# A change to a kernel

A Trainium2 kernel in raw Bass. Each change is traced through the code before it is run; then its result is given, and at the end why.

## The inputs

From the reference program:

~~~python
D_MODEL = 1024
BATCH = 1
SEQ = 256
DEPTH = 2
N_HEADS = 16
HEAD_DIM = D_MODEL // N_HEADS
MOBA_BLOCK = 256
MOBA_TOPK = 3
Q_CHUNK = 32
ROPE_THETA = 10000.0
RWKV_HEAD = 64
RWKV_HEADS = D_MODEL // RWKV_HEAD
DECAY_LORA = 64
AAA_LORA = 64
GATE_LORA = 128
LNX_EPS = 64e-5
D_FF = ((8 * D_MODEL // 3 + 127) // 128) * 128
CONV_WIDTH = 3
N_MIXERS = 2
N_ATTN_LAYERS = (DEPTH + N_MIXERS - 1) // N_MIXERS
N_RWKV_LAYERS = DEPTH // N_MIXERS
RMS_EPS = 1e-6
_first_inputs = first_inputs
_narrow_inputs = first_inputs
CHUNK = 64
Q_BLOCK = 128
MEM_LEN = 256
ROPE_THETA_2 = 500000.0
LN_EPS = 1e-5
DEEPNORM_ALPHA = (2.0 * DEPTH) ** 0.25
DEEPNORM_BETA = (8.0 * DEPTH) ** -0.25
DIFF_HEADS = 8
DIFF_HEAD_DIM = 64
DIFF_ROPE_DIM = DIFF_HEAD_DIM // 4
MLA_HEADS = 8
MLA_Q_RANK = 256
MLA_KV_RANK = 256
MLA_ROPE_DIM = 32
MLA_NOPE_DIM = 96
MLA_V_DIM = 128
IDX_HEADS = 16
IDX_DIM = 64
IDX_ROPE_DIM = IDX_DIM // 4
IDX_TOPK_MAX = 256
MEM_HEADS = 4
N_GROUPS = 4
EXPERTS_PER_GROUP = 4
def setup_inputs(seed=0):
    out = dict(first_inputs(seed))
    for name, value in second_inputs(seed + 1).items():
        if name != "x":
            out[name + "_2"] = value
    return out
def setup_inputs(seed=0):
    import zlib
    import numpy as np
    out = dict(_drawn_inputs(seed))
    spreads = {}
    factors = {'a_lambda_2': 8.0,
     'a_subln_g_2': 8.0,
     'b_q_norm_g_2': 8.0,
     'b_kv_norm_g_2': 8.0,
     'moe_b_group_2': 8.0,
     'moe_b_expert_2': 8.0}
    for name, (base, spread) in spreads.items():
        noise = np.random.default_rng([zlib.crc32(name.encode()), seed]).standard_normal(out[name].shape)
        drawn = base * np.exp(spread * noise) if base else spread * noise
        out[name] = jnp.asarray(drawn.astype(out[name].dtype))
    for name, factor in factors.items():
        out[name] = (out[name] * factor).astype(out[name].dtype)
    return out
~~~

## The kernel

This version passes the check below. Parts that the changes do not touch are left out, as marked.

~~~python
import math
from collections import namedtuple
from contextlib import ExitStack, contextmanager, nullcontext
import numpy as np
import concourse.bass as bass
from concourse import mybir
F32 = mybir.dt.float32
F32R = mybir.dt.float32r
I32 = mybir.dt.int32
ALU = mybir.AluOpType
ACT = mybir.ActivationFunctionType
AX = mybir.AxisListType.X
P = 128
SEQ = 256
D = 1024
T = SEQ // P
KD = D // P
COLS = 512
F_FF = ((8 * D // 3 + 127) // 128) * 128
FT = F_FF // P
# ... lines 21 to 31 left out
HEADS, HD = 16, 64
ALPHA = 4.0 ** 0.25
LN_EPS, RMS_EPS, LNX_EPS = 1e-5, 1e-6, 64e-5
# ... lines 35 to 43 left out
BLK = 2048
# ... lines 45 to 49 left out
    COL[_n] = _at
    _at += _w
# ... lines 52 to 58 stand in the diff
    def up(self, step=1, runs=1):
        self.count += step * runs
        return self.sem
    def at(self, n):
        return self.base + n
def build_program(nc, d, out):
    with ExitStack() as ctx:
        def sb(name, shape, dt=F32):
            return ctx.enter_context(nc.sbuf_tensor(name, shape, dt))
        ring = sb("ring", [P, SLOTS, UNIT])
        h = sb("h", [P, T, D])
        xT = sb("xT", [P, KD, SEQ])
        rows = sb("rows", [P, 2, D])
        ident = sb("ident", [P, P])
# ... lines 73 to 77 left out
        stat = sb("stat", [P, 128])
# ... lines 79 to 84 left out
        def open_part():
            space = ExitStack()
# ... lines 87 to 101 left out
        def bank(b):
            return ps[:, b, :]
        def blk(i):
            return span(i, i + 1)
        def fill(pe, n, b=7, x=None):
            x = ident[:] if x is None else x
            wide = x.rearrange("p (o f) -> p o f", o=1).broadcast_to([P, 2, P])
            for _ in range(n):
                pe.matmul(bank(b)[:, 0:2 * P].rearrange("p (o f) -> p o f", o=2), x, wide, start=True, stop=True, skip_group_check=True)
        def tok(i):
            return blk(i).rearrange("p (t f) -> p t f", t=T)
        def fm(i):
            return blk(i).rearrange("p (k s) -> p k s", k=KD)
        def col(name, i, n=1):
            return cols[:, COL[name] + i:COL[name] + i + n]
        signals = {}
        def sig(name):
            if name not in signals:
                signals[name] = Signal(ctx.enter_context(nc.semaphore(name)))
            return signals[name]
        end, running, open_block = {}, [], ExitStack()
# ... lines 123 to 133 left out
        def until(s, n=None):
            return s.sem, s.count if n is None else s.at(n)
        def link(eng, name, ins, step=1):
            s = sig(name)
            ins.then_inc(s.up(step), step)
            eng.wait_ge(s.sem, s.count)
# ... lines 140 to 174 left out
        def stream(block, n, ahead=None):
            first = pos["issued"]
# ... lines 177 to 189 left out
        def unit_done(j, signal):
            release[j] = signal.sem, signal.count
        def next_unit(n=1):
            pos["unit"] += n
            return pos["unit"] - n
        bn, mv = stat[:, 8:32].rearrange("p (t c s) -> p t c s", t=T, c=2), stat[:, 32:36].rearrange("p (t s) -> p t s", t=T)
# ... lines 196 to 201 stand in the diff
            row_stats(dve, t, c).then_inc(sig("dve_step").up(), 1)
        def scale_rows_by_parts(dve):
            rows_in = sig("rows_loaded")
            for bias in unscaled:
                dve.wait_ge(rows_in.sem, rows_in.base)
                for t in range(T):
                    link(dve, "dve_step", dve.tensor_tensor(h[:, t, :], h[:, t, :], rows[:, 0, :], ALU.mult))
# ... lines 209 to 211 left out
                        link(dve, "dve_step", dve.tensor_tensor(h[:, t, :], h[:, t, :], rows[:, 1, :], ALU.add))
# ... lines 213 to 217 left out
        ms, std, rstd, shift, warm = stat[:, 2:4], stat[:, 4:6], stat[:, 6:8], stat[:, 36:38], stat[:, 38:39]
# ... lines 219 to 221 left out
        def mean_squares(dve, x, first):
            if first:
                for t in range(T):
                    dve.wait_ge(sig(f"x_loaded{t}").sem, 16)
# ... lines 226 to 228 left out
            else:
                dve.wait_ge(*until(sig("dve_step")))
# ... lines 231 to 233 left out
            ms_ready = sig("mean_square")
            if x == "ln":
                dve.tensor_scalar(ms, var, LN_EPS, None, ALU.add).then_inc(ms_ready.up(), 1)
            else:
                link(dve, "dve_step", dve.tensor_tensor(ms, mean, mean, ALU.mult))
# ... lines 239 to 246 stand in the diff
            dve.wait_ge(root.sem, root.at(1))
            if norm.kind == "ln":
                link(dve, "dve_step", dve.reciprocal(rstd, std))
                dve.scalar_tensor_tensor(shift, mean, -1.0, rstd, ALU.mult, ALU.mult).then_inc(inv_ready.up(), 1)
            else:
                dve.reciprocal(rstd, std).then_inc(inv_ready.up(), 1)
                dve.wait_ge(inv_ready.sem, inv_ready.at(1))
            first, second = row_halves()
            for t, c in ((0, first), (0, second), (1, second)):
                if norm.kind == "ln":
                    ins = dve.tensor_scalar(h[:, t, c], h[:, t, c], mean[:, t:t + 1], rstd[:, t:t + 1], ALU.subtract, ALU.mult)
                else:
                    ins = dve.tensor_scalar(norm.src[:, t, c], h[:, t, c], rstd[:, t:t + 1], None, ALU.mult)
# ... lines 260 to 265 stand in the diff
            act.activation(std, ms, ACT.Sqrt).then_inc(root.up(), 1)
            act.wait_ge(inv_ready.sem, inv_ready.at(1))
            for c in row_halves()[:1]:
                if norm.kind == "ln":
                    ins = act.activation(h[:, 1, c], h[:, 1, c], ACT.Identity, bias=shift[:, 1:2], scale=rstd[:, 1:2])
                else:
                    ins = act.activation(norm.src[:, 1, c], h[:, 1, c], ACT.Copy, scale=rstd[:, 1:2])
                ins.then_inc(ready.up(), 1)
        def norm_pe(pe, norm, place, after):
            ready, tp = [sig("normed_dve"), sig("normed_act")], sig("transposed")
            for k in range(KD):
                for t in range(T):
                    if norm.kind != "rows" and k % 4 == 0:
                        done = ready[0] if t == 0 or k else ready[1]
                        pe.wait_ge(done.sem, done.at(1 if k == 0 else 2 + t))
                    if norm.kind == "rows" and t == 0:
                        for x in {0: ("early_rows", "act"), 2: ("rows", "dve")}.get(k, ()):
                            pe.wait_ge(*end[x])
                    ins = pe.transpose(place(k)[:, t * P:(t + 1) * P], norm.src[:, t, k * P:(k + 1) * P], ident[:])
                if k in after:
                    ins.then_inc(tp.up(after[k]), after[k])
# ... lines 287 to 292 stand in the diff
            return k + 1 if k < 4 else KD
        def gain_of(norm, k):
            return norm.gain if norm.gain.shape[-1] == 1 else norm.gain[:, k:k + 1]
        def from_rows(x, scale=None):
            return Norm("rows", scale, None, x, False)
        def norm_x_act(act, norm, xs, k):
            tp, made, high, split = sig("transposed"), sig("x_made"), sig("x_high"), sig("x_split")
            if norm.kind == "ln":
                for m in ((0, 1) if k == 0 else (k + 1,)):
                    if m < KD:
                        act.wait_ge(tp.sem, tp.at(split_turned(m)))
                        act.activation(xT[:, m, :], split_place(m), ACT.Identity, bias=norm.bias[:, m:m + 1], scale=norm.gain[:, m:m + 1]).then_inc(made.up(), 1)
                act.wait_ge(made.sem, made.at(k + 1))
                act.copy(xs[0][:, k, :], xT[:, k, :]).then_inc(high.up(), 1)
                return
            if norm.kind == "turned":
                used = sig("chunk_used")
                if k == 0:
                    act.wait_ge(*end["turned_rows"])
# ... lines 312 to 314 left out
                act.copy(xs[0][:, k, :], turned_place(k)).then_inc(high.up(), 1)
                return
            act.wait_ge(tp.sem, tp.at(split_turned(k)))
            if k >= 6:
                act.wait_ge(split.sem, split.at(k - 1))
            if norm.gain is None:
                act.copy(xs[0][:, k, :], split_place(k)).then_inc(high.up(), 1)
            else:
                act.activation(xs[0][:, k, :], split_place(k), ACT.Copy, scale=gain_of(norm, k)).then_inc(high.up(), 1)
        def norm_x_dve(dve, norm, xs, k):
# ... lines 325 to 328 left out
            elif norm.gain is None:
                ins = dve.tensor_tensor(xs[1][:, k, :], (turned_place if norm.kind == "turned" else split_place)(k), xs[0][:, k, :].bitcast(F32), ALU.subtract)
            else:
                ins = dve.scalar_tensor_tensor(xs[1][:, k, :], split_place(k), gain_of(norm, k), xs[0][:, k, :].bitcast(F32), ALU.mult, ALU.subtract)
            ins.then_inc(split.up(), 1)
# ... lines 334 to 350 stand in the diff
                        else:
                            act.activation(xT[:, k, :], place(k), ACT.Identity, bias=bias[:, k:k + 1], scale=gain[:, k:k + 1]).then_inc(from_act.up(), 1)
# ... lines 353 to 372 stand in the diff
            with new_block() as block:
                ms_ready, root, inv_ready, rows_in, done = sig("mean_square"), sig("row_root"), sig("inverse_ready"), sig("rows_loaded"), sig("rows_done")
                centred = sig("centred")
                @block.scalar
                def _(act):
                    act.wait_ge(ms_ready.sem, ms_ready.at(1))
                    act.activation(std, ms, ACT.Sqrt).then_inc(root.up(), 1)
                @block.vector
                def _(dve):
                    mean_squares(dve, "ln", False)
                    dve.wait_ge(rows_in.sem, rows_in.base)
                    dve.wait_ge(*end["act"])
                    dve.scalar_tensor_tensor(h[:, 0, :], h[:, 0, :], mean[:, 0:1], rows[:, 0, :], ALU.subtract, ALU.mult).then_inc(centred.up(), 1)
                    dve.wait_ge(root.sem, root.at(1))
                    dve.reciprocal(rstd, std).then_inc(inv_ready.up(), 1)
                    dve.wait_ge(centred.sem, centred.at(1))
                    dve.wait_ge(inv_ready.sem, inv_ready.at(1))
                    dve.scalar_tensor_tensor(h[:, 0, :], h[:, 0, :], rstd[:, 0:1], rows[:, 1, :], ALU.mult, ALU.add).then_inc(done.up(), 1)
                    for f, c in enumerate(row_halves()):
                        dve.scalar_tensor_tensor(h[:, 1, c], h[:, 1, c], mean[:, 1:2], rows[:, 0, c], ALU.subtract, ALU.mult).then_inc(centred.up(), 1)
# ... lines 393 to 402 left out
        def transpose_all(pairs, scale=None, late=False):
            with new_block() as block:
                tp, free = sig("transposed"), [sig("act_evacuated"), sig("dve_evacuated")]
# ... lines 406 to 446 left out
            link(dve, "dve_step", dve.tensor_tensor(b[:, :, half:rot], v[:, :, 0:half], wide(sin[:, half:rot]), ALU.mult))
            return dve.tensor_tensor(v, a, b, ALU.add)
        PART = 1024
        def split_act(act, high, x, ready):
            act.copy(high, x).then_inc(ready.up(), 1)
# ... lines 452 to 458 left out
        def split_operands(bufs, width):
            close_part()
            with ExitStack() as space:
                opened[0] += 1
                yield [[space.enter_context(nc.sbuf_tensor(f"{name}_{x}{opened[0]}", shape, F32R))[:] for x in "hl"]
                       for name, shape in (("x", [P, KD, SEQ]), ("w", [P, bufs, width]))]
            open_part()
# ... lines 466 to 472 stand in the diff
                return ring[:, (j0 + q // KD) % SLOTS, (q % KD) * COLS:(q % KD + 1) * COLS]
            def evacuate(evac, q):
# ... lines 475 to 478 left out
            def _(act):
# ... lines 480 to 492 left out
                if "pe" in end and not carry:
                    act.wait_ge(*end["pe"])
# ... lines 495 to 517 left out
            def _(dve):
                def split_weights(q):
                    dve.wait_ge(high.sem, high.at(q + 1))
                    split_dve(dve, ws[1][:, q % BUFS, :], source(q), ws[0][:, q % BUFS, :]).then_inc(split.up(), 1)
# ... lines 522 to 526 left out
                for q in range(n):
                    if norm is not None and q < KD:
                        norm_x_dve(dve, norm, xs, q)
                    elif q < KD and q % 2 == 0 and not kept:
                        dve.wait_ge(x_high.sem, x_high.at(q // 2 + 1))
                        split_dve(dve, xs[1][:, q:q + 2, :], src[:, q:q + 2, :], xs[0][:, q:q + 2, :]).then_inc(x_split.up(), 1)
                    if norm is None or q:
                        split_weights(q)
                    if q % KD == KD - 1:
                        unit_done(j0 + q // KD, split)
# ... lines 537 to 543 stand in the diff
                return
            if norm.kind == "rows":
# ... lines 546 to 553 stand in the diff
                pe.wait_ge(x_split.sem, x_split.at(q + 1))
            elif q < KD and q % 2 == 0 and not kept:
# ... lines 556 to 562 stand in the diff
                used, evac, tail = sig("chunk_used"), sig("act_evacuated"), sig("rows_finished")
                rows_in = sig("rows_loaded")
                @block.tensor
                def _(pe):
# ... lines 567 to 571 left out
                    for q in range(apart):
                        u, k = q // KD, q % KD
                        chunk_ready(pe, q, norm, kept)
                        if (u >= 2 or carry) and k == 0:
                            pe.wait_ge(evac.sem, evac.at(T * (u - 1) + lead))
# ... lines 577 to 585 left out
                    if residual is not None:
                        for t in range(T):
# ... lines 588 to 591 left out
                            last.then_inc(tail.up(), 1)
                        fill(pe, 4)
                rows_free = end.get("dve")
                def load_rows(sp):
                    if row_src:
                        sp.wait_ge(*rows_free)
                    for i, r in enumerate(row_src):
                        sp.dma_start(rows[:, i, :], r.rearrange("(o f) -> o f", o=1).broadcast_to([P, D])).then_inc(rows_in.up(16), 16)
                def act_evac(act, u):
# ... lines 601 to 606 left out
                def dve_evac(dve, u, t):
                    if residual is not None:
                        if u < units - 1:
# ... lines 610 to 616 stand in the diff
                            dve.wait_ge(sig("rotary_loaded").sem, 32)
# ... lines 618 to 624 stand in the diff
                products = until(used)
                def finish(act):
                    act.wait_ge(*products)
                    for t in range(T):
                        act.copy(dest(units - 1, t), bank(T * ((units - 1) % 2) + t)).then_inc(evac.up(), 1)
# ... lines 630 to 635 stand in the diff
                    pe.wait_ge(free.sem, free.at(n + m // 2 - 3))
                for k in range(KD):
                    last = pe.matmul(bank((n + 3 + m // 2) % 4)[:, (m % 2) * SEQ:(m % 2 + 1) * SEQ], w[:, k, m * P:(m + 1) * P],
                                     src[:, k, :], start=(k == 0), stop=(k == KD - 1))
# ... lines 640 to 642 left out
        def project_features(src, dst, units=2, act_aside=None, dve_aside=None, norm=None, operands=None, later=False):
            j0 = next_unit(units)
            with nullcontext(operands) if operands else split_operands(BUFS, COLS) as (xs, ws), new_block() as block:
# ... lines 646 to 658 left out
                def act_evac(act, u):
# ... lines 660 to 685 left out
            def finish(act):
                act.wait_ge(*products)
                for n in range(2):
                    o = dst[:, 4 * (units - 1) + 2 * n:4 * (units - 1) + 2 * n + 2, :]
                    act.copy(o, bank(2 * ((units - 1) % 2) + n).rearrange("p (m s) -> p m s", m=2)).then_inc(evac.up(), 1)
            return finish
        def attention(maps, q, k, v, dv, o, scale, masked, work, diff=False, halves=False):
# ... lines 693 to 702 left out
            with new_block() as block:
# ... lines 704 to 740 left out
                def _(dve):
# ... lines 742 to 744 left out
                    for i in range(maps + MIX):
                        if i < maps:
# ... lines 747 to 750 left out
                            for t in range(T):
                                c = slice(at[t], at[t] + width[t])
                                if masked:
                                    dve.tensor_tensor_reduce(s_sb[:, b, c], bank(s_bank[i % ns])[:, c], mask[:, t, 0:width[t]], -scale, -MASKED, ALU.add, ALU.min,
                                                             accum_out=nmax[:, b, t:t + 1]).then_inc(s_out.up(), 1)
# ... lines 756 to 767 left out
                                link(dve, "dve_step", dve.tensor_scalar(rs[:, b, :], rs[:, b, :], nlam[:], None, ALU.mult))
# ... lines 769 to 850 left out
        def tables_dve(dve):
            def step(ins):
                link(dve, "dve_step", ins)
# ... lines 854 to 894 left out
            for t in range(T):
                for n, (c, s, half) in enumerate([(cosd, sind, DIFF_ROPE // 2), (cosr, sinr, MLA_ROPE // 2)]):
# ... lines 897 to 899 left out
                    dve.tensor_copy(c[:, t, half:2 * half], cs)
                    dve.tensor_scalar(s[:, t, 0:half], sn, -1.0, None, ALU.mult)
# ... lines 902 to 915 stand in the diff
                for u in range(n_units + 1):
                    order += [(u, c) for c in range(4) if u < n_units] + [(u - 1, c) for c in (4, 5) if u]
                number = {x: q for q, x in enumerate(order)}
# ... lines 919 to 927 left out
                with new_block() as block:
                    x_ready, high, split, used = (sig(x) for x in ("x_split", "weights_high", "weights_split", "chunk_used"))
                    biased, conv_ready, act_ready, hid_made, hid_high, hid_ready = (sig(x) for x in ("gate_biased", "conv_ready", "gate_active", "hidden_made", "hidden_high", "hidden_ready"))
                    rows_in, ahead_in, summed = sig("rows_loaded"), sig("ahead_loaded"), sig("rows_finished")
                    def wait_used(eng, u, c):
# ... lines 933 to 941 stand in the diff
                        for u, c in order:
                            pe.wait_ge(split.sem, split.at(number[u, c] + 1))
                            w = [chunk(part, u, c) for part in range(2)]
# ... lines 945 to 960 left out
                        pe.wait_ge(hid_ready.sem, hid_ready.at(n_units))
                        for t in range(T):
                            for n in range(2):
                                for c in (4, 5):
                                    mm = quarter(n_units - 1, c, t, n)
                                mm.then_inc(summed.up(), 1)
                        fill(pe, 4, 0)
                    @block.scalar
                    def _(act):
                        def split_chunk(u, c):
                            q = number[u, c]
                            if c == 0:
                                act.wait_ge(loaded[(j0 + u) % SLOTS].sem, 16 * ((j0 + u) // SLOTS + 1))
# ... lines 974 to 982 stand in the diff
                            act.dma_start(rows[:, n, :], r.rearrange("(o f) -> o f", o=1).broadcast_to([P, D])).then_inc(rows_in.up(16), 16)
                        for u in range(n_units + 1):
                            b = u % 2
                            if u < n_units:
# ... lines 987 to 996 left out
                                for f in range(2):
                                    ft = 2 * u + f
                                    act.activation(conv[:, b, f, :], g[:, f, :], ACT.Identity, bias=col("conv_b", layer * FT + ft),
                                                   scale=col("conv_w", (layer * 3 + 2) * FT + ft)).then_inc(biased.up(), 1)
# ... lines 1001 to 1009 left out
                        if ahead:
                            act.wait_ge(ahead_in.sem, ahead_in.count)
                        load_root(act)
                    @block.vector
                    def _(dve):
# ... lines 1015 to 1022 stand in the diff
                            b = u % 2
                            if u < n_units:
                                for c in range(4):
                                    if (u, c) not in EARLY:
                                        split_chunk(u, c)
# ... lines 1028 to 1042 left out
                            if u < n_units:
                                wait_used(dve, u, 3)
                                dve.wait_ge(act_ready.sem, act_ready.at(u + 1))
# ... lines 1046 to 1057 stand in the diff
            open_part()
        def first_attention():
            project(6, norm=split_norm("rms", col("norm_mix", 0, KD), z=tok(0), first=True), dest=lambda u, t: tok(u // 2)[:, t, (u % 2) * COLS:(u % 2 + 1) * COLS],
                    rotary=lambda u: (8, HD, 0, HD, cos0, sin0, blk(3)) if u < 4 else None)
# ... lines 1062 to 1068 left out
        def rwkv():
            BKs = span(3, 5).rearrange("p (m c w s) -> p m c w s", m=KD, c=NCH, w=2)
            UV = span(6, 8).rearrange("p (c g m v) -> p c g m v", c=NCH, g=2, m=KD)
            gT = fm(9)
# ... lines 1073 to 1080 stand in the diff
            g2, hidden = tails[1][:, 0:1024], tails[1][:, 1024:1792]
            hw, ha, hg = hidden[0:64, 0:256], hidden[0:64, 256:512], hidden[:, 512:768]
            def features(x):
# ... lines 1084 to 1094 left out
            root = mask.rearrange("p t s -> p (t s)")[0:HEADS, 0:SEQ]
# ... lines 1096 to 1103 left out
            W_HID, A_HID, G_HID, W_OUT, A_OUT, G_OUT, K_OUT, R_OUT, V_OUT, LAST = 0, 1, 2, 3, 7, 11, 15, 19, 23, 27
            with new_block() as block:
                mix_ready, mm, evac = [sig(f"mix_ready_{x}") for x in "wagkrv"], sig("product_ready"), sig("act_evacuated")
                c_in, g2_in = sig("small_loaded"), sig("gate_lora_loaded")
                kk_raw, kx_ready, sq, ss_mm, nrm, inv_ready, wide_mm, wide_used = (sig(x) for x in (
                    "kk_ready", "keys_scaled", "squares_ready", "scores_ready", "row_root", "inverse_ready", "spread_ready", "spread_used"))
                rk_ready, bonus_mm, cum_ready, diff_ready = sig("bonus_terms"), sig("transposed"), sig("cumsum_ready"), sig("cumsum_before")
                exp_ready, exp_used = sig("exps_ready"), sig("exps_used")
                @block.vector
# ... lines 1113 to 1126 stand in the diff
                    dve.wait_ge(evac.sem, evac.at(W_OUT + 4))
                    for m in range(KD):
# ... lines 1129 to 1135 left out
                    dve.tensor_tensor(sgm, cum, sgm, ALU.subtract).then_inc(diff_ready.up(), 1)
                    dve.wait_ge(evac.sem, evac.at(K_OUT + 4))
                    for m in range(KD):
                        dve.tensor_scalar(kk[:, m, :], kx[:, m, :], col("k_k", m), None, ALU.mult).then_inc(kk_raw.up(), 1)
# ... lines 1140 to 1143 left out
                    dve.reciprocal(rin, root).then_inc(inv_ready.up(), 1)
# ... lines 1145 to 1172 left out
                    dve.tensor_copy(bonus[:].rearrange("p c m -> p (c m)"), bank(4)[:, 0:NCH * KD]).then_inc(sig("dve_step").up(), 1)
# ... lines 1174 to 1186 left out
                    def up(n, wo, hid):
                        for f in range(4):
                            pe.wait_ge(evac.sem, evac.at(n + f - 3))
                            for m in range(2):
                                c = (2 * f + m) * P
                                last = pe.matmul(bank((n + 3 + f) % 4)[:, m * SEQ:(m + 1) * SEQ], wo[:, c:c + P], hid, start=True, stop=True)
                            last.then_inc(mm.up(), 1)
# ... lines 1194 to 1244 left out
                def _(act):
# ... lines 1246 to 1250 left out
                    def product(n):
# ... lines 1252 to 1255 left out
                    for n, dst, bias in ((W_OUT, sgm, "w0"), (A_OUT, ax, "a0")):
                        for f in range(4):
                            src = product(n + f)
# ... lines 1259 to 1264 left out
                    def copy_values(u):
                        for t in range(T):
                            src = product(V_OUT + 2 * u + t)
# ... lines 1268 to 1309 left out
            VY, NT_BANK, X_BANK, M_BANK, STEP_BANK = 0, 2, 4, 6, 7
# ... lines 1311 to 1336 left out
            with new_block() as block:
# ... lines 1338 to 1534 left out
                        act.wait_ge(sig("mean_square").sem, sig("mean_square").at(c + 1))
# ... lines 1536 to 1539 left out
                def _(dve):
                    def step(ins):
                        link(dve, "dve_step", ins)
# ... lines 1543 to 1593 left out
                    for c in range(NCH):
# ... lines 1595 to 1611 left out
                        dve.tensor_tensor(by_pair(Y), by_pair(Y), by_head(sm), ALU.subtract).then_inc(sig("centred").up(), 1)
# ... lines 1613 to 1619 left out
                        dve.tensor_scalar(stat[:, 16:24], sm, 1.0 / HD, LNX_EPS, ALU.mult, ALU.add).then_inc(sig("mean_square").up(), 1)
# ... lines 1621 to 1627 left out
                        dve.wait_ge(sig("row_root").sem, sig("row_root").at(c + 1))
                        step(dve.reciprocal(stat[:, 48:56], stat[:, 32:40]))
                        step(dve.tensor_tensor(by_pair(Y), by_pair(Y), by_head(stat[:, 48:56]), ALU.mult))
# ... lines 1631 to 1640 stand in the diff
                def _(sp):
                    wait(sp, "u_ready", NCH)
# ... lines 1643 to 1648 stand in the diff
        def final_norm_act(act, q):
            if q == 1:
                ms_ready, root = sig("mean_square"), sig("row_root")
                act.wait_ge(ms_ready.sem, ms_ready.at(1))
                act.activation(std, ms, ACT.Sqrt).then_inc(root.up(), 1)
        def final_norm_dve(dve, q):
            if q == 0:
                mean_squares(dve, "rms", False)
            if q == 2:
                root, rows_in = sig("row_root"), sig("rows_loaded")
                dve.wait_ge(root.sem, root.at(1))
# ... lines 1660 to 1671 left out
        def differential():
# ... lines 1673 to 1679 left out
            with new_block() as block:
                sq, ms, root = sig("squares_ready"), sig("mean_square"), sig("row_root")
# ... lines 1682 to 1699 left out
                    link(dve, "dve_step", dve.tensor_scalar(stat[:, 48:49], col("subln", 0), 1.0 - LAMBDA_INIT, None, ALU.mult))
# ... lines 1701 to 1705 left out
                        dve.tensor_tensor(x, x, r.broadcast_to([P, T, 4, P]), ALU.mult).then_inc(sig("dve_step").up(), 1)
# ... lines 1707 to 1716 left out
        def mixture(layer, gain, shift, store=None):
            row_src = (d["ln_g"][3 * layer + 2], d["ln_b"][3 * layer + 2])
# ... lines 1719 to 1722 left out
            space = ExitStack()
# ... lines 1724 to 1728 left out
            wide = space.enter_context(nc.sbuf_tensor(f"expert_inputs{layer}", [P, 2 * BLK], F32))[:]
# ... lines 1730 to 1738 left out
            bias, rank = w[:, 192:212], w[:, 212:216]
            sel, place = w[:, 224:256].rearrange("p (t g e) -> p t g e", t=T, g=4), w[:, 256:288]
# ... lines 1741 to 1743 left out
            hids = w[:, 1024:1152].rearrange("p (f s) -> p f s", f=2)
            put_w = blk(2)
            xs = [wide[:, b * BLK:(b + 1) * BLK].rearrange("p (k s) -> p k s", k=KD) for b in range(2)]
# ... lines 1747 to 1766 left out
            with new_block() as block:
                got, mm, e_in, e_out = sig("small_loaded"), sig("product_ready"), sig("max_ready"), sig("exps_ready")
                chosen, placed, known, high = sig("experts_chosen"), sig("tokens_placed"), sig("overflow_known"), sig("tokens_high")
                low, from_act, from_dve = sig("tokens_low"), sig("x_from_act"), sig("x_from_dve")
                gu, dn, summed, scaled, rows_in = sig("gate_up_done"), sig("down_done"), sig("experts_summed"), sig("rows_scaled"), sig("rows_loaded")
# ... lines 1772 to 1791 left out
                def at(i, u):
                    return i * EPG + u
# ... lines 1794 to 2055 left out
                    def step(ins):
                        link(dve, "dve_step", ins)
# ... lines 2058 to 2239 left out
                    def step(ins):
                        link(dve, "dve_step", ins)
# ... lines 2242 to 2310 left out
                        dve.tensor_scalar(mask[:, t, 0:hi - lo], left[:, lo:hi], TAKEN / 2, MASKED, ALU.is_gt, ALU.mult).then_inc(sig("dve_step").up(), 1)
# ... lines 2312 to 2503 left out
    before, upto = (s_ < t_).astype(f), (s_ <= t_).astype(f)
# ... lines 2505 to 2552 left out
~~~

## The check

Each version is built for the chip and then run in the instruction-level simulator with its race detector on. The run must end, and the outputs must be finite and agree with the reference within bounds. A version can fail by a data race, a semaphore race, a deadlock, NaN or inf, wrong values, a read of memory that it has not written, or a refusal by the build. The simulator fills memory that was never written with NaN and refuses most reads of bytes that still belong to an earlier tile. The race detector takes semaphore waits and drains, with what follows from them, as order. Queue order serves between TensorE's matmuls and transposes, except in the row-tile case below; on another engine it does not order a compute instruction's write after an earlier compute instruction's read, whatever the distance. It also counts as data races, when nothing orders them, two engines on one PSUM bank and 32-partition quadrant, reads included; two matmuls from different row tiles of one tiling mode into one bank and quadrant; and two Pool instructions in which different Q7 cores both read or both write the same 16 partitions, the cores being counted from each operand's start partition. A wait on an engine's compute instruction covers its earlier compute instructions. Most reads of SBUF or PSUM bytes last written under another tensor's name are refused, padding included.

## Change 1, to the kernel above

~~~diff
--- before.py
+++ after.py
@@ -52,7 +52,7 @@
 N_COLS = _at
 COL["ln_g"], COL["ln_b"] = 0, 6 * KD
 LN_COLS = 2 * 6 * KD
-Norm = namedtuple("Norm", "kind gain bias src first")
+Norm = namedtuple("Norm", "kind gain bias src first finish added busy", defaults=(None, None, ()))
 class Signal:
     def __init__(self, sem):
         self.sem, self.base, self.count = sem, 0, 0
@@ -196,6 +196,12 @@
         unscaled = []
         def row_stats(dve, t, c):
             return dve.bn_stats(bn[:, t, c, :], h[:, t, c * 512:(c + 1) * 512])
+        def add_rows_only(dve, t, c, product):
+            x = h[:, t, c * 512:(c + 1) * 512]
+            dve.tensor_tensor(x, x, product, ALU.add).then_inc(sig("rows_done").up(), 1)
+        def rows_left(order, busy, finish):
+            s = sig("rows_done")
+            end.update(finish=finish, busy=busy, added={x: (s.sem, s.count + n) for x, n in order.items()})
         def add_residual(dve, t, c, scale, product):
             x = h[:, t, c * 512:(c + 1) * 512]
             link(dve, "dve_step", dve.scalar_tensor_tensor(x, x, scale, product, ALU.mult, ALU.add))
@@ -239,8 +245,50 @@
                 dve.scalar_tensor_tensor(ms, ms, RMS_EPS, var, ALU.add, ALU.add).then_inc(ms_ready.up(), 1)
         def row_halves():
             return [slice(f * 512, (f + 1) * 512) for f in range(2)]
+        ss = stat[:, 8:12].rearrange("p (t c) -> p t c", t=T)
+        scaled_ident = blk(2)[:, 0:T * P].rearrange("p (t s) -> p t s", t=T)
+        def rms_act(act, norm, between=None):
+            sq, ms_ready, root = sig("row_stats"), sig("mean_square"), sig("row_root")
+            for t in range(T):
+                for c, f in enumerate(row_halves()):
+                    if not norm.first:
+                        act.wait_ge(*norm.added[t, c])
+                    elif c == 0:
+                        act.wait_ge(sig(f"x_loaded{t}").sem, 16)
+                    act.activation(blk(1)[:, (2 * t + c) * 512:(2 * t + c + 1) * 512], h[:, t, f], ACT.Square, accum_out=ss[:, t, c:c + 1]).then_inc(sq.up(), 1)
+                    if between is not None and t == 0 and c == 0:
+                        between()
+                act.wait_ge(ms_ready.sem, ms_ready.at(t + 1))
+                act.wait_ge(sq.sem, sq.at(2 * t + 2))
+                act.activation(std[:, t:t + 1], ss[:, t, 1:2], ACT.Sqrt, bias=ms[:, t:t + 1], scale=1.0 / D).then_inc(root.up(), 1)
+        def rms_dve(dve, norm, between=None):
+            sq, ms_ready, root, ready = sig("row_stats"), sig("mean_square"), sig("row_root"), sig("normed_dve")
+            for t in range(T):
+                if norm.finish is not None:
+                    norm.finish(dve, t)
+                dve.wait_ge(sq.sem, sq.at(2 * t + 1))
+                dve.tensor_scalar(ms[:, t:t + 1], ss[:, t, 0:1], 1.0 / D, RMS_EPS, ALU.mult, ALU.add).then_inc(ms_ready.up(), 1)
+                if between is not None and t == 0:
+                    between()
+                dve.wait_ge(root.sem, root.at(t + 1))
+                link(dve, "dve_step", dve.reciprocal(rstd[:, t:t + 1], std[:, t:t + 1]))
+                dve.tensor_scalar(scaled_ident[:, t, :], ident[:], rstd[:, t:t + 1], None, ALU.mult).then_inc(ready.up(), 1)
+        def rms_pe(pe, norm, place, bank_of, after):
+            ready, tp = sig("normed_dve"), sig("transposed")
+            late = [k for k in range(KD) if bank_of(k) in norm.busy]
+            for t in range(T):
+                pe.wait_ge(ready.sem, ready.at(t + 1))
+                for n, k in enumerate([k for k in range(KD) if k not in late] + late if t == 0 else range(KD)):
+                    if t == 0 and late and k == late[0]:
+                        pe.wait_ge(*norm.added[1, 1])
+                    ins = pe.matmul(place(k)[:, t * P:(t + 1) * P], h[:, t, k * P:(k + 1) * P], scaled_ident[:, t, :], start=True, stop=True, skip_group_check=True)
+                    if t and k in after:
+                        ins.then_inc(tp.up(after[k]), after[k])
         def norm_dve(dve, norm):
             if norm.kind in ("rows", "turned"):
+                return
+            if norm.kind == "rms":
+                rms_dve(dve, norm)
                 return
             root, inv_ready, ready = sig("row_root"), sig("inverse_ready"), sig("normed_dve")
             mean_squares(dve, norm.kind, norm.first)
@@ -260,6 +308,9 @@
                 ins.then_inc(ready.up(), 1)
         def norm_act(act, norm):
             if norm.kind in ("rows", "turned"):
+                return
+            if norm.kind == "rms":
+                rms_act(act, norm)
                 return
             ms_ready, root, inv_ready, ready = sig("mean_square"), sig("row_root"), sig("inverse_ready"), sig("normed_act")
             act.wait_ge(ms_ready.sem, ms_ready.at(1))
@@ -287,6 +338,8 @@
         def split_place(k):
             return bank(2 + k)[:, 0:SEQ] if k < 6 else bank(k)[:, SEQ:2 * SEQ]
         SPLIT_AFTER = {0: 1, 1: 1, 2: 1, 3: 1, 7: 4}
+        def split_bank(k):
+            return 2 + k if k < 6 else k
         def turned_place(k):
             return bank(4 + k % 4)[:, k // 4 * SEQ:(k // 4 + 1) * SEQ]
         def split_turned(k):
@@ -334,17 +387,22 @@
         def split_norm(kind, gain, bias=None, z=None, first=False):
             if kind == "ln":
                 unscaled.append(bias is not None)
-            return Norm(kind, gain, bias, z if kind == "rms" else h, first)
+            if first or kind == "ln":
+                return Norm(kind, gain, bias, h, first)
+            return Norm(kind, gain, None, h, False, end["finish"], end["added"], end["busy"])
         def norm(kind, gain, bias=None, z=None, fills=(3, 4)):
-            norm = Norm(kind, gain, bias, z if kind == "rms" else h, False)
+            norm = split_norm(kind, gain, bias)
+            unscaled.clear()
+            def bank_of(k):
+                return k // 2 if kind == "ln" else (k // 2 + 3) % 4
             def place(k):
-                return bank(k // 2)[:, (k % 2) * SEQ:(k % 2 + 1) * SEQ]
+                return bank(bank_of(k))[:, (k % 2) * SEQ:(k % 2 + 1) * SEQ]
             with new_block() as block:
                 tp, from_act, from_dve = sig("transposed"), sig("x_from_act"), sig("x_from_dve")
                 @block.scalar
                 def _(act):
                     norm_act(act, norm)
-                    for k in (0, 1, 4, 5):
+                    for k in range(KD) if bias is None else (0, 1, 4, 5):
                         act.wait_ge(tp.sem, tp.at((k | 1) + 1))
                         if bias is None:
                             act.activation(xT[:, k, :], place(k), ACT.Copy, scale=gain[:, k:k + 1]).then_inc(from_act.up(), 1)
@@ -353,20 +411,19 @@
                 @block.vector
                 def _(dve):
                     norm_dve(dve, norm)
-                    for k in (2, 3, 6, 7):
+                    for k in () if bias is None else (2, 3, 6, 7):
                         dve.wait_ge(tp.sem, tp.at((k | 1) + 1))
-                        if bias is None:
-                            ins = dve.tensor_scalar(xT[:, k, :], place(k), gain[:, k:k + 1], None, ALU.mult)
-                        else:
-                            ins = dve.tensor_scalar(xT[:, k, :], place(k), gain[:, k:k + 1], bias[:, k:k + 1], ALU.mult, ALU.add)
-                        ins.then_inc(from_dve.up(), 1)
+                        dve.tensor_scalar(xT[:, k, :], place(k), gain[:, k:k + 1], bias[:, k:k + 1], ALU.mult, ALU.add).then_inc(from_dve.up(), 1)
                 @block.tensor
                 def _(pe):
                     fill(pe, fills[0], end["bank"])
-                    norm_pe(pe, norm, place, {1: 2, 3: 2, 5: 2, 7: 2})
+                    if kind == "rms":
+                        rms_pe(pe, norm, place, bank_of, {1: 2, 3: 2, 5: 2, 7: 2})
+                    else:
+                        norm_pe(pe, norm, place, {1: 2, 3: 2, 5: 2, 7: 2})
                     fill(pe, fills[1])
             end.update(act=until(from_act), dve=until(from_dve))
-            end["features"] = [until((from_act, from_dve)[k // 2 % 2], k // 4 * 2 + k % 2 + 1) for k in range(KD)]
+            end["features"] = [until(from_act, k + 1) if bias is None else until((from_act, from_dve)[k // 2 % 2], k // 4 * 2 + k % 2 + 1) for k in range(KD)]
             if kind != "rms":
                 unscaled.append(bias is not None)
         def norm_out(store):
@@ -466,7 +523,7 @@
         BUFS, FIRST_FILL = 4, 9
         TURN_AT = 12
         EVAC_AT = BUFS - 1
-        def split_projection(block, j0, units, src, xs, ws, act_evac, dve_evac, act_first=None, act_between=None, dve_between=None, norm=None, kept=False, carry=None, later=False):
+        def split_projection(block, j0, units, src, xs, ws, act_evac, dve_evac, act_first=None, act_between=None, dve_between=None, norm=None, kept=False, carry=None, later=False, rows_later=False):
             x_high, x_split, high, split, used = (sig(x) for x in ("x_high", "x_split", "weights_high", "weights_split", "chunk_used"))
             n = KD * units
             def source(q):
@@ -537,7 +594,7 @@
                     if dve_between is not None:
                         dve_between(dve, q)
                     evacuate(lambda u, k: dve_evac(dve, u, k // 2) if k in (0, 2) else None, q)
-                for t in range(T):
+                for t in () if rows_later else range(T):
                     dve_evac(dve, units - 1, t)
         def open_rows(pe, norm):
             if norm is None or norm.kind == "turned":
@@ -546,8 +603,11 @@
                 norm_pe(pe, norm, split_place, SPLIT_AFTER)
             else:
                 fill(pe, FIRST_FILL if norm.first else 3, end["bank"])
-                norm_pe(pe, norm, split_place, SPLIT_AFTER)
-                fill(pe, 1 if norm.first else 2, 0)
+                if norm.kind == "rms":
+                    rms_pe(pe, norm, split_place, split_bank, SPLIT_AFTER)
+                else:
+                    norm_pe(pe, norm, split_place, SPLIT_AFTER)
+                fill(pe, 0 if norm.first else 2, 0)
         def chunk_ready(pe, q, norm, kept=False):
             x_split, split = sig("x_split"), sig("weights_split")
             if norm is not None and q < KD:
@@ -556,7 +616,7 @@
                 pe.wait_ge(x_split.sem, x_split.at(q // 2 + 1))
             pe.wait_ge(split.sem, split.at(q + 1))
         def project(units, dest=None, src=None, rotary=None, residual=None, row_src=(), loads_due=None, norm=None, act_aside=None, dve_aside=None, operands=None, kept=False, carry=None, later=False, turn=None):
-            lead = T if carry else 0
+            lead, plain = T if carry else 0, residual == 1.0
             src = xT if src is None else src
             j0 = next_unit(units)
             with nullcontext(operands) if operands else split_operands(BUFS, COLS) as (xs, ws), new_block() as block:
@@ -610,7 +670,10 @@
                             dve.wait_ge(used.sem, used.at(KD * (u + 1)))
                         else:
                             dve.wait_ge(tail.sem, tail.at(t + 1))
-                        add_residual(dve, t, u, residual, bank(T * (u % 2) + t))
+                        if plain:
+                            add_rows_only(dve, t, u, bank(T * (u % 2) + t))
+                        else:
+                            add_residual(dve, t, u, residual, bank(T * (u % 2) + t))
                     elif rotary is not None and rotary(u) is not None:
                         heads, dh, at, rot, cos, sin, tmp = rotary(u)
                         if j0 == 0 and u == 0:
@@ -618,7 +681,7 @@
                         dve.wait_ge(evac.sem, evac.at(lead + T * u + t + 1))
                         link(dve, "dve_step", rope(dve, dest(u, t), heads, dh, at, rot, cos[:, t, :], sin[:, t, :], tmp))
                         end["turned"] = until(sig("dve_step"))
-                split_projection(block, j0, units, src, xs, ws, act_evac, dve_evac, act_between=act_aside, dve_between=dve_aside, norm=norm, kept=kept, carry=carry, later=later)
+                split_projection(block, j0, units, src, xs, ws, act_evac, dve_evac, act_between=act_aside, dve_between=dve_aside, norm=norm, kept=kept, carry=carry, later=later, rows_later=plain)
                 stream(block, units if loads_due is None else loads_due, first_loads if j0 == 0 else load_rows)
             if residual is None:
                 end.update(pe=until(used), act=until(evac), dve=until(sig("weights_split")))
@@ -630,6 +693,12 @@
                 return finish
             else:
                 end.update(pe=until(tail), dve=until(sig("dve_step")), bank=7)
+                if plain:
+                    ends = [until(tail, t + 1) for t in range(T)]
+                    def finish_rows(dve, t):
+                        dve.wait_ge(*ends[t])
+                        add_rows_only(dve, t, units - 1, bank(T * ((units - 1) % 2) + t))
+                    rows_left({(0, 0): -1, (1, 0): 0, (0, 1): 1, (1, 1): 2}, (T * ((units - 1) % 2) + 1,), finish_rows)
         def project_fm(pe, w, src, n, out_bank, free):
             for m in range(4):
                 if m % 2 == 0 and n + m // 2 >= 4:
@@ -902,14 +971,16 @@
                     dve.tensor_copy(s[:, t, half:2 * half], sn)
                     yield
         def ffn_stage(n_units, layer, norm, row_src=(), ahead=()):
-            j0 = next_unit(n_units)
+            j0, last = next_unit(n_units), bool(row_src)
             close_part()
             close_part()
             bufs = 4
             with ExitStack() as space:
                 def parts_of(name, shape):
                     return [space.enter_context(nc.sbuf_tensor(f"{name}_{x}{layer}", shape, F32R))[:] for x in "hl"]
-                xs, ws, hids = parts_of("ffn_x", [P, KD, SEQ]), parts_of("ffn_w", [P, bufs, PART]), parts_of("ffn_hid", [P, 2, 2, SEQ])
+                xs = parts_of("ffn_x", [P, KD, SEQ])
+                both = space.enter_context(nc.sbuf_tensor(f"ffn_w{layer}", [P, bufs, 2, PART], F32R))
+                ws, hids = [both[:, :, part, :] for part in range(2)], parts_of("ffn_hid", [P, 2, 2, SEQ])
                 act_out = blk(0)[:, 0:1024].rearrange("p (b f s) -> p b f s", b=2, f=2)
                 conv = blk(0)[:, 1024:2048].rearrange("p (b f s) -> p b f s", b=2, f=2)
                 order = []
@@ -933,9 +1004,7 @@
                         eng.wait_ge(used.sem, used.at(number[u, c] + 1))
                     @block.tensor
                     def _(pe):
-                        fill(pe, 3, end["bank"])
-                        norm_pe(pe, norm, split_place, SPLIT_AFTER)
-                        fill(pe, 4, 0)
+                        rms_pe(pe, norm, split_place, split_bank, SPLIT_AFTER)
                         def quarter(u, c, t, n):
                             return three(pe, bank(4 + 2 * t + n), [x[:, u % 2, c - 4, t * P:(t + 1) * P] for x in hids], [chunk(part, u, c)[:, n * 512:(n + 1) * 512] for part in range(2)],
                                          u == 0 and c == 4, u == n_units - 1 and c == 5)
@@ -974,9 +1043,7 @@
                             if q >= bufs:
                                 act.wait_ge(used.sem, used.at(q - bufs + 1))
                             split_act(act, chunk(0, u, c), source(u, c), high)
-                        act.wait_ge(*end["pe"])
-                        split_chunk(0, 0)
-                        norm_act(act, norm)
+                        rms_act(act, norm, lambda: split_chunk(0, 0))
                         for k in range(KD):
                             norm_x_act(act, norm, xs, k)
                         for n, r in enumerate(row_src):
@@ -1015,8 +1082,7 @@
                         def split_chunk(u, c):
                             dve.wait_ge(high.sem, high.at(number[u, c] + 1))
                             split_dve(dve, chunk(1, u, c), source(u, c), chunk(0, u, c)).then_inc(split.up(), 1)
-                        norm_dve(dve, norm)
-                        split_chunk(0, 0)
+                        rms_dve(dve, norm, lambda: split_chunk(0, 0))
                         for k in range(KD):
                             norm_x_dve(dve, norm, xs, k)
                         for u in range(n_units + 1):
@@ -1046,12 +1112,19 @@
                                 dve.tensor_tensor(act_out[:, b], act_out[:, b], up, ALU.mult).then_inc(hid_made.up(), 1)
                                 dve.wait_ge(hid_high.sem, hid_high.at(u + 1))
                                 split_dve(dve, hids[1][:, b], act_out[:, b], hids[0][:, b]).then_inc(hid_ready.up(), 1)
-                        for t in range(T):
+                        for t in range(T) if last else ():
                             for c in range(2):
                                 dve.wait_ge(summed.sem, summed.at(2 * t + c + 1))
                                 add_residual(dve, t, c, 1.0, bank(4 + 2 * t + c))
                     stream(block, n_units)
                 end.update(pe=until(summed), dve=until(sig("dve_step")), bank=0)
+                if not last:
+                    ends = {(t, c): until(summed, 2 * t + c + 1) for t in range(T) for c in range(2)}
+                    def finish_rows(dve, t):
+                        for c in range(2):
+                            dve.wait_ge(*ends[t, c])
+                            add_rows_only(dve, t, c, bank(4 + 2 * t + c))
+                    rows_left({(t, c): 2 * t + c + 1 for t in range(T) for c in range(2)}, (6, 7), finish_rows)
                 if ahead:
                     end.update(rows=until(ahead_in), early_rows=until(ahead_in), act=until(sig("hidden_high")))
             open_part()
@@ -1073,8 +1146,8 @@
             sgm, xx = fm(4), fm(0)
             kx, ax, rx = fm(8), fm(2), fm(5)
             pc = stat[:, 64:96].rearrange("p (m c) -> p m c", m=KD)
-            norm("rms", col("norm_mix", KD, KD), z=tok(0))
-            j0 = next_unit(7)
+            norm("rms", col("norm_mix", KD, KD), fills=(0, 3))
+            j0, features_in = next_unit(7), end["features"]
             tails = [ring[:, (j0 + i) % SLOTS, 2 * BLK:3 * BLK] for i in range(SLOTS)]
             spare = tails[2]
             ARs = [tails[i].rearrange("p (m c w s) -> p m c w s", m=KD, c=NCH // 2, w=2) for i in (3, 0)]
@@ -1113,14 +1186,15 @@
                 def _(dve):
                     def step(ins):
                         link(dve, "dve_step", ins)
-                    for x in ("act", "dve"):
-                        dve.wait_ge(*end[x])
-                    link(dve, "dve_step", dve.tensor_tensor(xx[:, :, 1:SEQ], xT[:, :, 0:SEQ - 1], xT[:, :, 1:SEQ], ALU.subtract))
-                    link(dve, "dve_step", dve.tensor_scalar(xx[:, :, 0:1], xT[:, :, 0:1], -1.0, None, ALU.mult))
                     for n, x in enumerate("wagkrv"):
                         if x == "v":
                             dve.wait_ge(mm.sem, mm.at(A_HID + 1))
                         for k in range(KD):
+                            if n == 0 and k in (0, 2, 4):
+                                g = slice(k, KD if k == 4 else k + 2)
+                                dve.wait_ge(*features_in[g.stop - 1])
+                                dve.tensor_tensor(xx[:, g, 1:SEQ], xT[:, g, 0:SEQ - 1], xT[:, g, 1:SEQ], ALU.subtract)
+                                step(dve.tensor_scalar(xx[:, g, 0:1], xT[:, g, 0:1], -1.0, None, ALU.mult))
                             dve.scalar_tensor_tensor(mixes[x][:, k, :], xx[:, k, :], col("mu", mu_of[x] * KD + k), xT[:, k, :], ALU.mult, ALU.add).then_inc(mix_ready[n].up(), 1)
                     dve.wait_ge(mix_ready[5].sem, mix_ready[5].at(KD))
                     dve.wait_ge(c_in.sem, c_in.at(64))
@@ -1631,10 +1705,6 @@
                         step(dve.tensor_tensor(Y, Y, lnx[0], ALU.mult))
                         dve.tensor_tensor(Z, Y, W2, ALU.add).then_inc(n["z_ready"].up(), 1)
                     gate(NCH - 1)
-                    for t in range(T):
-                        for u in range(2):
-                            dve.wait_ge(out_done.sem, out_done.at(T * t + u + 1))
-                            add_residual(dve, t, u, 1.0, bank(OUT_BANK + 2 * t + u))
                 first = pos["issued"]
                 pos["issued"] = first + 3
                 @block.sync
@@ -1643,6 +1713,12 @@
                     for j in range(first, first + 3):
                         load(sp, j)
             end.update(pe=until(out_done), dve=until(sig("dve_step")), bank=6)
+            ends = {(t, u): until(out_done, T * t + u + 1) for t in range(T) for u in range(2)}
+            def finish_rows(dve, t):
+                for u in range(2):
+                    dve.wait_ge(*ends[t, u])
+                    add_rows_only(dve, t, u, bank(OUT_BANK + 2 * t + u))
+            rows_left({(t, u): 2 * t + u + 1 for t in range(T) for u in range(2)}, (OUT_BANK + 2, OUT_BANK + 3), finish_rows)
         memK, memV = fm(0), tok(1)
         def ln_cols(i):
             return col("ln_g", i * KD, KD), col("ln_b", i * KD, KD)
~~~

### Trace

1. The hunks in order.
   - `Norm` gains `finish added busy`.
   - `add_rows_only` and `rows_left` are added; they use `rows_done`.
   - `ss` takes stat 8:12 and `scaled_ident` takes blk(2). `rms_act`, `rms_dve` and `rms_pe` are added; Square scratch goes to blk(1).
   - `norm_dve` and `norm_act` branch to them. `split_bank` is added.
   - `split_norm` reads `end`. `norm` moves its rms banks to 3,0,1,2 and all rms evacuation to ACT.
   - `ffn_stage` interleaves the two halves of `ffn_w`, drops fills, drops `act.wait_ge(*end["pe"])`, and defers its adds unless `last`.
   - `rwkv` waits per feature group and defers its adds.

2. Counts of `rows_done` in `project` with two units. The adds of unit 0 come inside the block, so count already includes both when `rows_left` runs. The map `{(0, 0): -1, (1, 0): 0, (0, 1): 1, (1, 1): 2}` gives the first add count-1, the second count, and the deferred adds +1 and +2. `finish_rows` for t=0 and then t=1 makes exactly those two increments. In `ffn_stage` and `rwkv` no add is made before, and `2 * t + c + 1` gives 1,2,3,4 in the order `finish_rows` issues them. The values agree.

3. Can the three engines of the rms norm lock up? ACT t=0 waits `added[0,0]` and `added[0,1]`, both made by `norm.finish(dve, 0)` or earlier. DVE then waits `sq.at(1)`, writes `ms`, and waits root 1. ACT waits `ms_ready.at(1)` and sq 2, then writes root 1. For t=1 DVE first runs finish(1), which needs only tail or summed from earlier PE work. `between` on DVE waits `high`, raised by ACT's own `between` after its first Square. PE waits only forward. No cycle is seen.

4. Same-engine reads. Sqrt reads `ss[:, t, 1:2]` after `sq.at(2 * t + 2)`. The reciprocal is linked on `dve_step` before `scaled_ident` reads rstd. `ms` passes through `ms_ready`. Each closes on a semaphore.

5. Arithmetic. `ms` = ss0/D + eps and Sqrt(ss1/D + ms) give the root of the mean square plus eps. The product `h[:, t, kP..].T @ diag(rstd)` gives the transposed, scaled rows. It is an fp32 matmul with start and stop, and nothing accumulates, so clearing a bank's bits is harmless under the Trainium skill's PSUM page. `accum_out` and bias are [P,1] columns, legal for ACT.

6. PSUM after `project`. Unit 1 lies in banks 2 and 3; `busy` is (3,). `split_bank` over k is 2,3,4,5,6,7,6,7, so late is [1]. For t=0 PE waits `normed_dve` 1, which follows finish(0)'s read of bank 2. Before k=1 it waits `added[1,1]`, which follows the read of bank 3. Bank 2 cannot collide with the add because that add precedes the token PE waits on. Closed.

7. PSUM after `ffn_stage`. The sums lie in banks 4..7. The following `norm` uses 3,3,0,0,1,1,2,2, so no k is late. The closing `fill(pe, fills[1])` writes bank 7, which finish(1) reads; PE passed `ready.at(2)` first, and that increment follows finish(1) on DVE. The opening fill count is 0. After `rwkv`, `busy` holds the t=1 pair and every k in it waits `added[1,1]`; the t=0 pair is read before `ready` 1. Closed whichever value `OUT_BANK` has.

8. `norm` counts. ACT increments `from_act` for k=0..7 in order, so `until(from_act, k + 1)` is right. `tp` rises by 2 at k=1,3,5,7 of t=1, and k waits (k|1)+1 = 2,2,4,4,6,6,8,8. `split_norm` appends to `unscaled` for ln and `unscaled.clear()` removes it; the old append at the end still follows. An earlier pending entry would be lost, but `scale_rows_by_parts` applies entries ahead of a residual; the consuming lines are left out.

9. `rwkv` start. At k=0 g is 0:2 with the wait at features_in[1]; at k=2, 2:4; at k=4, 4:8 with features_in[7]. The untagged `tensor_tensor` precedes a linked `tensor_scalar` on DVE, and that wait covers it, so the mixes read settled xx. The first products go to bank 3 by `(n + 3) % 4`; that bank holds k=0,1, whose evacuation is `from_act` 2, already behind the first mix. Bank 0 comes only after the whole w mix, hence after feature 7. For the reads of `xT`, the block's old `end` waits are covered by these.

10. Could an early w mix overwrite `scaled_ident` in blk(2) while PE still reads it for later k? Only w at k=0..3 is early. Its address is in left-out lines, so nothing printed shows an overlap. xx in blk(0) follows ffn's act_out reads: DVE's own by its waits on `dve_step`, ACT's by DVE's waits on `hid_high`.

11. The dropped `act.wait_ge(*end["pe"])`. `split_chunk(0, 0)` now writes `ffn_w` slot 0 after `added[0,0]`, which after `project` means only `used` 8, with PE still reading unit 1's operands. Do the bytes coincide? ffn_x takes 2 × 8 KiB, so slot 0 spans 16 to 24 KiB above a base reached after two `close_part` calls, while `project` closes one before its 32 KiB. The projection's operands therefore sit above an outer part whose size is left out. The new `[P, bufs, 2, PART]` layout brings the low half from 32 KiB down to 20 KiB, so both halves lie inside 24 KiB. That is consistent with slot 0 falling in the outer part, but the size is not printed. Other slots are written after the norm, behind all old PE work. No overlap is demonstrated.

12. Scratch and early operands. For the first norm, blk(1) and blk(2) receive k and v only after products that follow the norm. x is covered by `x_loaded`, through ACT to DVE to PE. `ident` is now read by DVE; its writer and DVE's wait for it are left out. Later norms write blk(1) after `added[0,0]`; after `rwkv` this leaves out-products running, whose operand address is left out.

13. Weighing. Every printed count and bank closes. The riskiest new access is ACT's early write of `ffn_w` slot 0 in step 11, with a data race as the failure if the outer part is under 24 KiB. The regrouped layout, which puts both halves of slot 0 low, speaks against that. No printed line yields a fault, so a pass is forecast with that reservation.

Verdict before the run: it passes the check (chance of passing: 66 in 100).

### Result

The version passed the check.

## Why change 1 passed

A near version failed with a data race:

~~~text
RaceCondition: Single-core race (core 0)
WRITE(arena0_0) without proper synchronization with prior op READ(arena0_0) which is PE instruction #1950, but this WRITE is only synchronized with PE instructions through #1944.
Prior Instruction I-3729 :  PE Matmult out=[dt.float32@ps_set+1920:[[4096, 128], [1, 128]]] in=[dt.float32@arena0_0_set+128:[[6144, 128], [1, 128]], dt.float32@h_set+1920:[[2048, 128], [1, 128]]] start_tensor_calc=True stop_tensor_calc=True tile_size=(128, 128) tile_position=(0, 0)  update:S[transposed]+=2
[cut]
~~~

From that version to this one:

~~~diff
--- before.py
+++ after.py
@@ -247,5 +247,5 @@
             return [slice(f * 512, (f + 1) * 512) for f in range(2)]
         ss = stat[:, 8:12].rearrange("p (t c) -> p t c", t=T)
-        scaled_ident = blk(0)[:, 0:T * P].rearrange("p (t s) -> p t s", t=T)
+        scaled_ident = blk(2)[:, 0:T * P].rearrange("p (t s) -> p t s", t=T)
         def rms_act(act, norm, between=None):
             sq, ms_ready, root = sig("row_stats"), sig("mean_square"), sig("row_root")
@@ -394,6 +394,8 @@
             norm = split_norm(kind, gain, bias)
             unscaled.clear()
+            def bank_of(k):
+                return k // 2 if kind == "ln" else (k // 2 + 3) % 4
             def place(k):
-                return bank(k // 2)[:, (k % 2) * SEQ:(k % 2 + 1) * SEQ]
+                return bank(bank_of(k))[:, (k % 2) * SEQ:(k % 2 + 1) * SEQ]
             with new_block() as block:
                 tp, from_act, from_dve = sig("transposed"), sig("x_from_act"), sig("x_from_dve")
@@ -417,5 +419,5 @@
                     fill(pe, fills[0], end["bank"])
                     if kind == "rms":
-                        rms_pe(pe, norm, place, lambda k: k // 2, {1: 2, 3: 2, 5: 2, 7: 2})
+                        rms_pe(pe, norm, place, bank_of, {1: 2, 3: 2, 5: 2, 7: 2})
                     else:
                         norm_pe(pe, norm, place, {1: 2, 3: 2, 5: 2, 7: 2})
~~~

The easiest place to break is the start of `rwkv`, where the old waits on `end["act"]` and `end["dve"]` became waits per feature group. At k=0 DVE waits only for `features_in[1]`, so ACT has seen `tp` at 2: PE has finished t=1, k=1, while k=2 to 7 may still be reading `scaled_ident`. DVE then writes `xx[:, 0:2]`, which is columns 0 to 511 of blk(0), since `xx` is `fm(0)`. `scaled_ident = blk(2)[:, 0:T * P]` keeps the operand out of those bytes.

The near version had it in `blk(0)`. The message's reader is the t=1, k=7 matmul: h offset 1920 is 1024 + 7·128, and arena offset 128 is the t=1 half, columns 128 to 255. PE is known only through #1944, six matmuls before #1950, which fits k=1. The message does not name the writer; likely it is the first `xx` write, because the group 2:4 starts at column 512.

The deciding rule comes from the stated check and the message: a compute instruction's write needs a wait or an explicit drain that covers an earlier compute instruction's read of the same bytes. In blk(2) the printed later user in `rwkv` is `ax`, which belongs to the A_OUT products, behind the w and a mixes and so behind `features_in[7]`. The mixes' own addresses are left out; the passing run reported no overlap there.

On a chip. No chip run of this version is shown, and a pass in the simulator leaves that open.

The trace in hindsight. The forecast was right, but the separation that decides the near version was not stated.

Step 10 is false at "Only w at k=0..3 is early." The `xx` writes of groups 0:2 and 2:4 also precede `features_in[7]`, and the first covers the columns that the near version's `scaled_ident` used. The step compared `xx` only with act_out.

Steps 6, 7 and 9 recount correctly for the printed lines. Step 9's bank for the first hidden product rests on left-out lines, as do step 8's callers, step 10's mix addresses, step 11's outer part size and step 12's `ident` writer and output operands. The pass settles these for this simulated run: no race was reported.

To carry over. When one wait for a whole producer is split into waits per group, check each write now issued after an early group against every operand that the producer's remaining instructions still read, scratch operands included.
